# A change to a kernel

A Trainium2 kernel in raw Bass. Each change is traced through the code before it is run; then its result is given, and at the end why.

## The inputs

From the reference program:

~~~python
D_MODEL = 1024
BATCH = 1
SEQ = 512
DEPTH = 1
EPS = 1e-6
D_FF = 2816
FFN_RES_WEIGHT = 0.5
CONV_DIM = D_MODEL
CONV_K = 3
GLA_HEADS = 4
GLA_DK = D_MODEL // 2 // GLA_HEADS
GLA_DV = D_MODEL // GLA_HEADS
GLA_QK = GLA_HEADS * GLA_DK
GLA_V = GLA_HEADS * GLA_DV
GATE_RANK = 16
GATE_TAU = 16.0
CHUNK = 64
IN_SIZES = (CONV_DIM, CONV_DIM, CONV_DIM, GLA_QK, GLA_QK, GLA_V, GATE_RANK, GLA_V, D_MODEL, D_MODEL)
IN_COLS = sum(IN_SIZES)
SPLIT_POINTS = tuple(int(s) for s in np.cumsum(IN_SIZES)[:-1])
GRID_W = 64
NA_HEADS = 8
NA_HEAD_DIM = 64
NA_WIDTH = NA_HEADS * NA_HEAD_DIM
NA_ROWS = 8
NA_COLS = 16
RET_HEADS = 4
RET_QK_DIM = 64
RET_V_DIM = 2 * RET_QK_DIM
RET_QK_WIDTH = RET_HEADS * RET_QK_DIM
RET_V_WIDTH = RET_HEADS * RET_V_DIM
RET_CHUNK = 128
ROPE_BASE = 10000.0
MIX_WIDTH = NA_WIDTH + RET_V_WIDTH
IN_WIDTH = 3 * NA_WIDTH + 2 * RET_QK_WIDTH + 2 * RET_V_WIDTH
D_FF_2 = 4 * D_MODEL
NEG = -1e30
F32 = jnp.float32
_drawn_inputs = setup_inputs
def setup_inputs(seed=0):
    out = dict(first_inputs(seed))
    for name, value in second_inputs(seed + 1).items():
        if name != "x":
            out[name + "_2"] = value
    return out
def setup_inputs(seed=0):
    import zlib
    import numpy as np
    out = dict(_drawn_inputs(seed))
    spreads = {}
    factors = {'norm_ffn1_g': 3.689,
     'gate_b': 3.791,
     'gla_norm_g': 8.0,
     'norm_ffn2_g': 6.05,
     'na_rpb_2': 127.178,
     'ret_norm_gain_2': 18.836,
     'norm_mix_2': 3.119,
     'norm_mlp_2': 9.711,
     'norm_final_2': 19.085}
    for name, (base, spread) in spreads.items():
        noise = np.random.default_rng([zlib.crc32(name.encode()), seed]).standard_normal(out[name].shape)
        drawn = base * np.exp(spread * noise) if base else spread * noise
        out[name] = __import__('jax').numpy.asarray(drawn.astype(out[name].dtype))
    for name, factor in factors.items():
        out[name] = (out[name] * factor).astype(out[name].dtype)
    return out
~~~

## The kernel

This version passes the check below. Parts that the changes do not touch are left out, as marked.

~~~python
from contextlib import ExitStack
import numpy as np
import concourse.bass as bass
from concourse import mybir
ALU = mybir.AluOpType
ACT = mybir.ActivationFunctionType
AX_X = mybir.AxisListType.X
F32 = mybir.dt.float32
F32R = mybir.dt.float32r
I32 = mybir.dt.int32
P = 128
T = 512
D = 1024
KT = D // P
# ... lines 15 to 17 left out
KB = 1024
# ... lines 19 to 32 left out
FG = [(0, 8), (8, 16), (16, 22)]
# ... lines 34 to 42 left out
    def add(self, ins):
        ins.then_inc(self.sem, 1)
        self.n += 1
    def wait(self):
        self.eng.wait_ge(self.sem, self.n)
JS = (7, 5)
# ... lines 49 to 55 stand in the diff
U0 = {}
BANK = []
FREE = []
EV0 = []
EVN = []
PAIR = {}
# ... lines 62 to 72 left out
def _units():
    plan = []
    def add(name, n, k0, k1, banks, pair=False):
        if pair:
            PAIR[len(plan)] = len(PAIR)
        plan.append((name, n, k0, k1, banks))
    def ffn(name, gu, dn, js):
        U0[name] = len(plan)
# ... lines 81 to 86 left out
    def rows(name, count, banks, *inputs):
        U0[name] = len(plan)
        for i in range(count):
            for w in inputs:
                add(w, i, 0, 8, banks)
    def two(name, i):
# ... lines 93 to 95 left out
        U0[name] = len(plan)
        for half in range(halves):
# ... lines 98 to 103 left out
    rows("conv", 8, 3, "w_cc", "w_cu", "w_cb")
    U0["ga"] = len(plan)
    for i in range(0, 8, 2):
        two("w_ga", i)
        add("w_oc", i, 0, 8, 7)
        add("w_oc", i + 1, 0, 8, 7)
    U0["gates"] = len(plan)
# ... lines 111 to 117 stand in the diff
    rows("rot", 2, 2, "w_rq", "w_rk")
    rows("nqk", 4, 2, "w_nq", "w_nk")
    rows("rg", 4, 2, "w_rg")
    rows("out2", 8, 7, "w_out2")
    U0["mlp"] = len(plan)
# ... lines 123 to 153 left out
    for u, (name, n, k0, k1, banks) in enumerate(plan):
# ... lines 155 to 232 left out
NU = len(_plan)
_at, _freed = _counts(_plan)
END = [(_at + i) % 7 for i in range(7)]
# ... lines 236 to 242 stand in the diff
DFIRST = [p for p in DPAIRS if p - 2 not in DPAIRS]
def group_of(p):
    return max(i for i, d in enumerate(DFIRST) if d <= p)
def blocks(u):
    name, n, k0, k1 = UNITS[u]
# ... lines 248 to 263 left out
def build(nc, dr, out):
    at = [int(nc.sbuf_base)]
    def sb(name, shape, dt=F32, off=None):
        nb = 4 * int(np.prod(shape[1:]))
        if off is None:
            off = (at[0] + 31) // 32 * 32
            at[0] = off + nb
        t = nc.alloc_sbuf_tensor_at(name, list(shape), dt, offset=off)
        return t, off
    X, _ = sb("X", [P, KT, T])
    Hhi, oHhi = sb("Hhi", [P, KT, T], F32R)
    Hlo, oHlo = sb("Hlo", [P, KT, T], F32R)
    EBD, _ = sb("EBD", [P, 4, 4, 8])
    Ahi, oAhi = sb("Ahi", [P, KT, T], F32R)
    Alo, oAlo = sb("Alo", [P, KT, T], F32R)
    RAWS, _ = sb("raw", [P, NRAW, 1024])
    WHS, _ = sb("wh", [P, NW, 1024], F32R)
    WLS, _ = sb("wl", [P, NW, 1024], F32R)
# ... lines 282 to 285 left out
    R, _ = sb("R", [P, T])
    SUM1, _ = sb("SUM1", [P, 3, T])
    SUM3, _ = sb("SUM3", [P, 3, T])
    SS, SS2 = SUM1[:, 0, :], SUM1[:, 2, :]
    TMS, _ = sb("tm", [P, NTMP, T + 8])
    TM = [TMS[:, i, :] for i in range(NTMP)]
    TMF = TMS[:, :, :].rearrange("p i n -> p (i n)")
    at[0] += 32
    vec, _ = sb("vec", [P, NVEC])
    gfm, _ = sb("gfm", [P, 8])
    ident, _ = sb("ident", [P, P])
    ones, _ = sb("ones", [P, P])
    st, _ = sb("st", [P, 8, 16])
    rt, _ = sb("rt", [P, 16])
    rt2, _ = sb("rt2", [P, 16])
    small, _ = sb("small", [P, 108])
    M = (at[0] + 31) // 32 * 32 + 128
    VT, _ = sb("VT", [P, 4, D], off=M)
    MC, _ = sb("MC", [P, KT, T], off=M)
    QR, _ = sb("QR", [P, 4, T], off=M + 16 * KB)
    KR, _ = sb("KR", [P, 4, T], off=M + 24 * KB)
    O, _ = sb("O", [P, KT, T], off=M + 16 * KB)
    MGhi, _ = sb("MGhi", [P, KT, T], F32R, off=M + 32 * KB + 64)
    QI, _ = sb("QI", [P, 4, T], off=M + 32 * KB)
    KS, _ = sb("KS", [P, 4, T], off=M + 40 * KB)
    MGlo, _ = sb("MGlo", [P, KT, T], F32R, off=M + 48 * KB + 64)
    MBF, _ = sb("MBF", [P, 8, 256], off=M)
    MThi, _ = sb("MThi", [P, 4, 4, 256], F32R, off=M + 32 * KB)
    MTlo, _ = sb("MTlo", [P, 4, 4, 256], F32R, off=M + 48 * KB)
    KST, _ = sb("KST", [P, T], off=M + 48 * KB)
    ST, _ = sb("ST", [P, T], off=M + 50 * KB)
    STATE, _ = sb("STATE", [P, 4, 256], off=M + 52 * KB)
    QO, _ = sb("QO", [P, 2, 256], off=M + 56 * KB)
    KE, _ = sb("KE", [P, 2, 256], off=M + 58 * KB)
    SCM, _ = sb("SCM", [P, T], off=M + 60 * KB)
    CAU, _ = sb("CAU", [P, T], off=M + 62 * KB)
    OT, _ = sb("OT", [P, 4, D], off=M)
    NQ, _ = sb("NQ", [P, 4, T], off=M)
    NK, _ = sb("NK", [P, 4, T], off=M + 8 * KB)
    VB, _ = sb("VB", [P, 8, T], off=M + 16 * KB)
    RB = [sb(f"RB{i}", [P, 2, BW], off=M + 32 * KB + 2304 * i)[0] for i in range(2)]
    NAM, _ = sb("NAM", [P, 3, 32], off=M + 37 * KB)
    RQ, _ = sb("RQ", [P, 2, T], off=M + 38 * KB)
    RK, _ = sb("RK", [P, 2, T], off=M + 42 * KB)
    RV, _ = sb("RV", [P, 4, T], off=M + 46 * KB)
    NV, _ = sb("NV", [P, 4, T], off=oAhi + 8 * KB)
    ROPE, _ = sb("ROPE", [P, 2, T], off=oAlo + 8 * KB)
    GD, _ = sb("GD", [P, GW], off=oAlo + 12 * KB)
    DG, _ = sb("DG", [P, 4, P], off=M + 54 * KB)
    KFB, _ = sb("KFB", [P, 2, 4, P], off=M + 56 * KB)
    RS, _ = sb("RS", [P, T], off=M + 62 * KB)
# ... lines 337 to 340 left out
    RS2, _ = sb("RS2", [P, T], off=oAlo)
    RS3, _ = sb("RS3", [P, T], off=oAlo + 2 * KB)
    PT2, _ = sb("PT2", [P, T], off=oAhi + 6 * KB)
    XF, _ = sb("XF", [P, P], off=oAlo + 15 * KB)
    XB, _ = sb("XB", [P, P], off=oAlo + 15 * KB + 512)
    YH, _ = sb("YH", [P, 4, T], off=oAhi + 8 * KB)
    BThi, _ = sb("BThi", [P, NP, 4, 256], F32R, off=M)
    BTlo, _ = sb("BTlo", [P, NP, 4, 256], F32R, off=M + 28 * KB)
# ... lines 349 to 354 stand in the diff
    BK = [PS[:, i, :] for i in range(8)]
    TA = [t[:, 0:T] for t in TM] + [SUM3[:, 0, :]]
    RT = [SS, SS2, RS[:, :]]
    G = [RQ[:, 0, :], RQ[:, 1, :], RK[:, 0, :], RK[:, 1, :]]
    RET_S = [SS2, SS, RS2[:, :], RS3[:, :]]
# ... lines 360 to 364 left out
    def f32(ap):
        return ap.bitcast(F32)
    def vc(name, i=0, n=1):
        return vec[:, VECO[name] + i:VECO[name] + i + n]
# ... lines 369 to 380 left out
    def src(u):
        name, n, k0, k1 = UNITS[u]
# ... lines 383 to 393 left out
    LEFT, RIGHT = slice(0, 256), slice(256, 512)
    def layer(u):
        return (u >= U0["glr"]) + (u >= U0["ffn2"]) + (u >= U0["mlp"])
    def sums_of(p):
        odd = PAIR[p] % 2
# ... lines 399 to 425 left out
    def sp_program(sp):
        for n in range(KT):
            sp.dma_start(X[:, n, :], dr["xt"][n]).then_inc(s[f"x{n}"], 16)
# ... lines 429 to 461 left out
    def pool_program(pool):
# ... lines 463 to 495 left out
        for t in range(4):
            pool.tensor_tensor(four(RV[:, t, :]), four(RV[:, t, :]),
                               small[:, 24 + 4 * t:28 + 4 * t].unsqueeze(2).broadcast_to([P, 4, P]),
                               ALU.subtract).then_inc(s["rvc"], 1)
# ... lines 500 to 520 left out
    def act_program(act):
        own = Own(act, s["ao"])
        def hi(u):
            if u >= NU or u == U0["glr"]:
                return
            n = 128 * blocks(u)
            act.wait_ge(s[f"raw{RSL[u]}"], RN[u])
            if WF[u] > 0:
                act.wait_ge(s["pe"], WF[u])
            act.activation(WH[WS[u]][:, 0:n], RAW[RSL[u]][:, 0:n], ACT.Copy).then_inc(s["wh"], 1)
        def pair_hi(p, k):
# ... lines 532 to 538 left out
            act.activation(split(WHF, p, k), part(p, k), ACT.Copy).then_inc(s["wh"], 1)
        def feed(u):
            if u in PAIR:
                pair_hi(u, 0)
            elif u - 1 in PAIR:
                pair_hi(u - 1, 1)
                pair_hi(u - 1, 2)
            else:
                hi(u)
        def tap(p, i):
# ... lines 549 to 552 left out
            act.activation(dst, BK[BANK[p][b]][:, LEFT], ACT.Copy).then_inc(s["tp"], 1)
        def pair_next(u, c):
            if u in PAIR:
# ... lines 556 to 565 stand in the diff
            if n > 2:
# ... lines 567 to 572 stand in the diff
            tap(p, 0)
            pair_hi(p, 4)
            tap(p, 1)
# ... lines 576 to 584 stand in the diff
            else:
                hi(v)
                hi(v + 1)
        def operands(i, kp):
            act.wait_ge(s["bf"], 4 * i + kp + 1)
            dst, blk = (MThi[:, :, kp, :], MBF[:, 0:4, :]) if i == 1 else (BThi[:, :, kp, :], BF[:, 0:NP, :])
            act.activation(dst, blk, ACT.Copy).then_inc(s["bh"], 1)
        def to_h(n, g):
            act.activation(Hhi[:, n, :], X[:, n, :], ACT.Copy, scale=g).then_inc(s["hh"], 1)
        def square(n):
            act.activation(SS if n == 0 else TA[n % 2], X[:, n, :], ACT.Square).then_inc(s["sq"], 1)
        def sums_hi(src, dst):
            act.activation(dst[:, 7, :], src, ACT.Copy).then_inc(s["sh"], 1)
        def rows(c, m, y, t):
            act.wait_ge(s["nm"], c)
            own.add(act.activation(y, m, ACT.Ln))
            own.wait()
            own.add(act.activation(y, y, ACT.Exp, scale=-0.5))
            own.wait()
            act.activation(t, y, ACT.Square).then_inc(s["na"], 1)
# ... lines 605 to 610 left out
        def ffn(f, after):
            def silu(u, j):
                act.wait_ge(s["ev"], EVN[u])
                act.activation(TA[2 + j % 2], TA[j % 2], ACT.Silu).then_inc(s["silu"], 1)
            def pair_a(j, k):
                act.wait_ge(s["ev"], EV0[GU[f, g] + 2 * k] + 4)
                act.activation(Ahi[:, k, :], TA[4 + k % 2], ACT.Copy).then_inc(s["ah"], 1)
            for g, (a, b) in enumerate(FG):
                for j in range(a, min(b, JS[f])):
                    u = GU[f, g] + 2 * (j - a)
                    kp = j - JS[f] + 5
                    if f == 0 and j == 0:
                        hi(3)
                        hi(4)
                        hi(5)
                        norm(1)
# ... lines 627 to 633 stand in the diff
                    if f == 0 and j < 3:
                        hi(6 + j)
                    elif j == JS[f] - 1:
# ... lines 637 to 643 left out
                    act.wait_ge(s["ev"], EVN[u + 1])
                    act.activation(Ahi[:, j - a, :], TA[6 + j % 2], ACT.Copy).then_inc(s["ah"], 1)
# ... lines 646 to 650 left out
                for j in range(first, b):
# ... lines 652 to 665 left out
                        pair_hi(v, 1)
                        pair_hi(v, 2)
                    else:
# ... lines 669 to 675 stand in the diff
                for n in range(KT):
                    u = DN[f, g] + n
                    if u in PAIR:
                        down_pair(u)
                    if u in PAIR or u - 1 in PAIR:
# ... lines 681 to 687 stand in the diff
        def after1(n):
            to_h(n, vc("gm", n))
            square(n)
        def after2(n):
# ... lines 692 to 695 left out
            act.activation(SS2 if n == 0 else TA[2 + n % 2], X[:, n, :], ACT.Square,
                           scale=vc("gf", n)).then_inc(s["sq"], 1)
# ... lines 698 to 705 left out
        def gla_mid(n):
# ... lines 707 to 719 left out
            elif 0 <= (n - 5) // 2 < 4:
                h = (n - 5) // 2
                act.wait_ge(s["od"], 2 * h + 1)
                act.activation(TA[5], O[:, osl(2 * h), :], ACT.Square).then_inc(s["osq"], 1)
                act.wait_ge(s["od"], 2 * h + 2)
                act.activation(TA[6], O[:, osl(2 * h + 1), :], ACT.Square).then_inc(s["osq"], 1)
                act.wait_ge(s["oss"], h + 1)
                sums_hi(TA[5], Hhi)
        def gla_end(n):
            if n % 2 == 0 and 0 <= (n - 2) // 2 < 4:
                h = (n - 2) // 2
                act.wait_ge(s["ktr"], h + 1)
                act.activation(KST[:, 0:3 * P], BK[3 if h % 2 == 0 else 5][:, 0:3 * P], ACT.Copy).then_inc(s["kstc"], 1)
        act.dma_start(RAWS[:, 0:2, 0:256], dr["w_first"][0]).then_inc(s["fd0"], 16)
        act.preload_act_table_set(LN_SET)
        for n in range(KT):
# ... lines 736 to 739 left out
            if n % 2 == 1 and n < 7:
# ... lines 741 to 743 left out
                act.activation(WHS[:, 0:2, c], RAWS[:, 0:2, c], ACT.Copy).then_inc(s["fh"], 1)
        hi(2)
        for n in range(KT):
            if n > 2:
                act.wait_ge(s["ss"], n - 2)
# ... lines 749 to 754 left out
        for i in range(8):
# ... lines 756 to 759 left out
            if i % 4 == 3:
                half = i // 4
# ... lines 762 to 776 left out
        for n in range(32):
# ... lines 778 to 782 left out
            if n >= 8:
                i, j = divmod(n - 8, 3)
                if j == 1:
                    act.wait_ge(s["ev"], EVN[u])
                    act.activation(TA[3], TM[2][:, 0:T], ACT.Copy, scale=vc("cw0", i)).then_inc(s["cvy"], 1)
                if j == 2 and i < 7:
                    act.wait_ge(s["ev"], EVN[u])
                    act.activation(Hhi[:, i, :], TA[1], ACT.Copy).then_inc(s["ah"], 1)
# ... lines 791 to 797 left out
        def second_left(p, func, second):
            act.wait_ge(s["pe"], PEN[p][6])
            act.activation(second[:, LEFT], BK[BANK[p][0]][:, LEFT], func, scale=-1.0).then_inc(s["tz"], 1)
# ... lines 801 to 804 left out
        for i in range(0, 8, 2):
# ... lines 806 to 810 left out
            if i == 0:
                act.wait_ge(s["ev"], EVN[p - 1])
                act.activation(Hhi[:, 7, :], TA[1], ACT.Copy).then_inc(s["ah"], 1)
# ... lines 814 to 821 left out
        for k, (name, i) in enumerate(GATES):
# ... lines 823 to 832 left out
            def gated_hi(r):
                act.wait_ge(s["rgm"], r + 1)
                act.activation(Hhi[:, r, :], TA[5 + r % 2 * 2], ACT.Copy).then_inc(s["ah"], 1)
# ... lines 836 to 851 left out
            elif i > 0:
                act.wait_ge(s["rgm"], i)
            first_row(p, func, first, second)
        second_left(p, func, second)
        for i in range(8):
# ... lines 857 to 868 stand in the diff
        act.dma_start(ROPE[:, :, :], dr["rope"]).then_inc(s["rope"], 16)
        act.dma_start(NAM[:, :, :], dr["nam"]).then_inc(s["nam"], 16)
        for i in range(4):
            u = U0["nv"] + i
            hi(u + 2)
# ... lines 874 to 876 left out
            if i == 3:
                act.wait_ge(s["rt"], 2)
                for t in range(4):
# ... lines 880 to 883 left out
                    act.activation(NV[:, t, :], BK[3 + t][:, :], ACT.Copy, scale=rt[:, t:t + 1]).then_inc(s["nvt"], 1)
        act.preload_act_table_set(LN_SET)
        act.activation(L1, vc("dec", 0, 16), ACT.Exp).then_inc(s["lga"], 1)
# ... lines 887 to 917 left out
        def ret_kv(h):
            kv = four(BK[RB_KV[h]][:, :])
            act.wait_ge(s["rkv"], (1, 2, 4, 3)[h])
            act.activation(SFB[h][0:64, 1, :], kv[0:64, 0, :], ACT.Copy).then_inc(s["rkc"], 1)
            act.activation(SFB[h][64:P, 2, :], kv[64:P, 3, :], ACT.Copy).then_inc(s["rkc"], 1)
        def ret_o(h):
# ... lines 924 to 927 left out
            act.activation(YH[:, h, :], BK[RB_O[h]][:, :], ACT.Copy).then_inc(s["roa"], 1)
            act.activation(RT[RT_Q[h]], BK[RB_O[h]][:, :], ACT.Square).then_inc(s["roa"], 1)
# ... lines 930 to 937 left out
        def na_t(p):
            act.wait_ge(s["nat"], p + 1)
            act.activation(PT[p % 3], BK[5][:, :], ACT.Copy).then_inc(s["ntc"], 1)
# ... lines 941 to 1121 left out
    def dve_program(dve):
        own = Own(dve, s["vo"])
        def lo(u):
            if u >= NU:
                return
            if u == U0["glr"]:
                dve.wait_ge(s[f"raw{RSL[u]}"], RN[u])
                for i, done in enumerate(("wh", "wl")):
                    w, g = (t[:, 128 * i:128 * i + 128].rearrange("p (k n) -> p k n", k=4) for t in (RAW[RSL[u]], KST))
                    dve.tensor_tensor(g, w, vc("gm", 4 * i, 4).unsqueeze(2).broadcast_to([P, 4, 32]),
                                      ALU.mult).then_inc(s[done], 1)
                return
            n = 128 * blocks(u)
            dve.wait_ge(s["wh"], WN[u])
            dve.tensor_tensor(WL[WS[u]][:, 0:n], RAW[RSL[u]][:, 0:n], f32(WH[WS[u]][:, 0:n]),
                              ALU.subtract).then_inc(s["wl"], 1)
        def pair_lo(p, k):
            dve.wait_ge(s["wh"], WN[p][k])
            dve.tensor_tensor(split(WLF, p, k), part(p, k), f32(split(WHF, p, k)), ALU.subtract).then_inc(s["wl"], 1)
# ... lines 1141 to 1155 left out
        def feed(u):
            if u in PAIR:
                total(u, 2)
                pair_lo(u, 0)
            elif u - 1 in PAIR:
                pair_lo(u - 1, 1)
                total(u - 1, 4)
                pair_lo(u - 1, 2)
            else:
                lo(u)
        def normed(i, kp):
# ... lines 1167 to 1169 left out
            elif i > 0:
                dve.wait_ge(s["wl"], WN[max(p for p in PAIR if layer(p) < i)][3])
# ... lines 1172 to 1176 left out
        def sums_of_blocks(i, kp):
            if i == 1:
                t1, t2, t3, t4, b11, b12, b21, b22 = (MBF[:, c, :] for c in range(8))
            else:
                b11, t1, t2, b21, t3, b22, t4, b12 = (BF[:, c, :] for c in range(8))
# ... lines 1182 to 1187 left out
            dve.scalar_tensor_tensor(out=t4, in0=t2, scalar=-1.0, in1=b21, op0=ALU.mult,
                                     op1=ALU.subtract).then_inc(s["bf"], 1)
        def low_blocks(i, kp):
            dve.wait_ge(s["bh"], 4 * i + kp + 1)
            if i == 1:
                dve.tensor_tensor(MTlo[:, :, kp, :], MBF[:, 0:4, :], f32(MThi[:, :, kp, :]),
                                  ALU.subtract).then_inc(s["bl"], 1)
            else:
                dve.tensor_tensor(BTlo[:, :, kp, :], BF[:, 0:NP, :], f32(BThi[:, :, kp, :]),
                                  ALU.subtract).then_inc(s["bl"], 1)
        def build(step):
# ... lines 1199 to 1201 left out
            elif what == "sums":
                sums_of_blocks(3, kp)
            else:
                low_blocks(3, kp)
        def merge(p, i, dst):
            b, c, t, kept = ((2, 3, 1, TA[0][:, LEFT]), (0, 4, 2, TA[0][:, RIGHT]), (1, 5, 3, TA[1][:, LEFT]))[i]
# ... lines 1208 to 1224 stand in the diff
            own.add(dve.tensor_tensor(left[:, 0, :], first_of(g, 2 * kp)[:, LEFT], right, ALU.subtract))
            last = dve.tensor_tensor(left[:, 1, :], middle, right, ALU.subtract)
            if kp == 3:
                last.then_inc(s["tf"], 1)
            else:
                own.add(last)
        def squares_middle(g, kp):
            t1, t2, t4 = (TF[:, kp, i, :] for i in (0, 3, 1))
            own.wait()
            own.add(dve.scalar_tensor_tensor(out=t2, in0=t1, scalar=-1.0, in1=t2, op0=ALU.mult, op1=ALU.subtract))
            own.wait()
            last = dve.scalar_tensor_tensor(out=t4, in0=t2, scalar=-1.0, in1=t4, op0=ALU.mult, op1=ALU.subtract)
            if kp == 3:
                last.then_inc(s["tf"], 1)
            else:
# ... lines 1240 to 1251 stand in the diff
            dve.wait_ge(s["pe"], PEN[p][6])
            dve.scalar_tensor_tensor(out=X[:, n, LEFT], in0=BK[BANK[p][0]][:, LEFT], scalar=-scale,
                                     in1=X[:, n, LEFT], op0=ALU.mult, op1=ALU.add).then_inc(s["ev"], 1)
        def closed(n):
            dve.wait_ge(s["sq"], 48 + n + 1)
# ... lines 1257 to 1262 stand in the diff
            if p not in DFIRST:
                down_last(p - 2, scale)
            pair_lo(p, 3)
            if lows and p in DFIRST:
                lows(2)
            pair_lo(p, 4)
            if v in PAIR:
                total(v, 2)
                pair_lo(v, 0)
            dve.wait_ge(s["ev"], EV0[p])
            merge(p, 0, TA[2][:, LEFT])
            if lows and p in DFIRST:
                lows(3)
            merge(p, 1, TA[1][:, RIGHT])
            dve.wait_ge(s["ev"], EV0[p] + 2)
            own.add(dve.scalar_tensor_tensor(out=X[:, n + 1, RIGHT], in0=TA[1][:, RIGHT], scalar=-scale,
# ... lines 1279 to 1284 stand in the diff
            else:
                lo(v)
            merge(p, 2, TA[2][:, RIGHT])
            dve.wait_ge(s["ev"], EV0[p] + 3)
            own.add(dve.scalar_tensor_tensor(out=X[:, n, :], in0=TA[2], scalar=scale, in1=X[:, n, :],
                                             op0=ALU.mult, op1=ALU.add))
            if v in PAIR:
                pair_lo(v, 2)
            else:
# ... lines 1294 to 1299 stand in the diff
            dve.wait_ge(s["hh"], base + n + 1)
            dve.scalar_tensor_tensor(out=Hlo[:, n, :], in0=X[:, n, :], scalar=g, in1=f32(Hhi[:, n, :]),
                                     op0=ALU.mult, op1=ALU.subtract).then_inc(s["hl"], 1)
        def add_square(n, sq, ss):
            dve.wait_ge(s["sq"], sq + n + 1)
            if n > 0:
                dve.wait_ge(s["ss"], ss + n - 1)
                dve.tensor_tensor(SS, SS, TA[n % 2], ALU.add).then_inc(s["ss"], 1)
        def sums_lo(n, src, hi, lo):
            dve.wait_ge(s["sh"], n)
            dve.tensor_tensor(lo[:, 7, :], src, f32(hi[:, 7, :]), ALU.subtract).then_inc(s["sl"], 1)
# ... lines 1311 to 1318 left out
        def norm(c, r, u=None):
# ... lines 1320 to 1322 left out
            newton(c, TA[6], TA[7], TA[8])(R[:, :]).then_inc(s["r"], 1)
            dve.wait_ge(s["r"], r)
        def root(c, dst, src):
            m, sq, y, t = (st[:, i, 0:4] for i in range(4))
# ... lines 1327 to 1335 left out
        def spread(r):
            dve.wait_ge(s["rrow"], r // 2)
            dve.tensor_copy(R[:, :], BK[7][:, :]).then_inc(s["r"], 1)
            dve.wait_ge(s["r"], r)
        def times_r(u, dst):
            dve.wait_ge(s["pe"], PEN[u])
            dve.tensor_tensor(dst, BK[BANK[u]][:, :], R[:, :], ALU.mult).then_inc(s["ev"], 1)
        def add_x(u, n):
            dve.wait_ge(s["pe"], PEN[u])
            dve.tensor_tensor(X[:, n, :], BK[BANK[u]][:, :], X[:, n, :], ALU.add).then_inc(s["ev"], 1)
        def h_lo(base, j, src):
            dve.wait_ge(s["ah"], base + j + 1)
            dve.tensor_tensor(Hlo[:, j, :], src, f32(Hhi[:, j, :]), ALU.subtract).then_inc(s["al"], 1)
        def a_lo(base, j, src):
            dve.wait_ge(s["ah"], base + j + 1)
            dve.tensor_tensor(Alo[:, j, :], src, f32(Ahi[:, j, :]), ALU.subtract).then_inc(s["al"], 1)
        def ffn(f, after, sums):
            def product(p, j):
# ... lines 1354 to 1360 left out
                dve.scalar_tensor_tensor(out=dst[:, LEFT], in0=BK[BANK[p][0]][:, LEFT], scalar=-1.0,
                                         in1=TA[3][:, LEFT], op0=ALU.mult, op1=ALU.mult).then_inc(s["ev"], 1)
            def turned(i):
                if i in (2, 4, 6):
                    turned_ends(i // 2 - 1)
# ... lines 1366 to 1372 stand in the diff
                    kp = j - JS[f] + 5
                    if f == 0 and j == 0:
                        lo(3)
                        lo(4)
# ... lines 1377 to 1383 stand in the diff
                        low_blocks(2 * f, kp - 1)
                    elif kp == 0:
                        normed(2 * f, kp)
                    dve.wait_ge(s["silu"], f * FT + j + 1)
                    own.add(dve.tensor_tensor(TA[4 + j % 2], TA[2 + j % 2], R[:, :], ALU.mult))
# ... lines 1389 to 1411 left out
                    dve.wait_ge(s["ev"], EVN[u + 1])
# ... lines 1413 to 1441 left out
                for n in range(KT):
# ... lines 1443 to 1448 left out
                        a_lo(38 * f + a, b - 1 - a, TA[4 + (b - 1) % 2])
                    feed(u + 2)
                    if g == 1 and n == 0:
# ... lines 1452 to 1458 stand in the diff
                    if g == 2:
                        if n > 0:
                            sums(n - 1)
                        dve.wait_ge(s["ev"], EVN[u])
                        after(n)
            sums(KT - 1)
# ... lines 1465 to 1470 left out
        def sums2(n):
            dve.wait_ge(s["sq"], 24 + 2 * n + 2)
            if n > 0:
                dve.wait_ge(s["ss"], 21 + 2 * n - 2)
                dve.tensor_tensor(SS, SS, TA[n % 2], ALU.add).then_inc(s["ss"], 1)
                dve.tensor_tensor(SS2, SS2, TA[2 + n % 2], ALU.add).then_inc(s["ss"], 1)
        def gate(h):
            z, e1, m = TA[h % 2], TA[2 + h % 2], TA[4 + h % 2]
            dve.wait_ge(s["gp"], h + 1)
            dve.tensor_scalar(z, BK[7][:, :], vc("gb", h), None, ALU.add).then_inc(s["gz"], 1)
# ... lines 1481 to 1484 left out
        def decays(h):
            b3 = chunks(KS[:, h, :])
            own.wait()
            dve.tensor_tensor(chunks(TA[0]), b3, b3[:, :, 31:32].broadcast_to([P, 8, C64]),
                              ALU.subtract).then_inc(s["dd"], 1)
            dve.tensor_tensor(chunks(TA[3]), b3[:, :, 63:64].broadcast_to([P, 8, C64]), b3,
                              ALU.subtract).then_inc(s["dd"], 1)
# ... lines 1492 to 1495 left out
        def evac_q(u, h):
# ... lines 1497 to 1501 left out
            dve.wait_ge(s["ev"], EVN[u])
# ... lines 1503 to 1505 left out
            dve.tensor_tensor(chunks(QI[:, h, :]), chunks(QR[:, h, :]),
                              EBD[:, h, 2, :].unsqueeze(2).broadcast_to([P, 8, C64]), ALU.mult).then_inc(s["qd"], 1)
        def evac_k(u, h):
# ... lines 1509 to 1515 left out
            dve.wait_ge(s["ev"], EVN[u])
# ... lines 1517 to 1568 left out
                dve.tensor_copy(TA[0], ps).then_inc(s["ev"], 1)
# ... lines 1570 to 1575 left out
                dve.tensor_tensor(u2[:, 2:T + 2], ps, TA[0], ALU.mult).then_inc(s["ev"], 1)
# ... lines 1577 to 1585 left out
                dve.tensor_tensor(TA[1], ps, TA[3], ALU.mult).then_inc(s["ev"], 1)
# ... lines 1587 to 1617 left out
                dve.tensor_tensor(KR[:, 3, :], BK[BANK[u]][:, :], R[:, :], ALU.mult).then_inc(s["ev"], 1)
# ... lines 1619 to 1669 left out
                dve.tensor_tensor(MC[:, i + r, :], BK[BANK[u]][:, :], TA[3 + r], ALU.mult).then_inc(s["ev"], 1)
# ... lines 1671 to 1714 left out
        for i in range(8):
            u = U0["og"] + i
            lo(u + 2)
            dve.wait_ge(s["pe"], PEN[u])
# ... lines 1719 to 1732 stand in the diff
            lo(U0["nv"] + i + 2)
            if i == 1:
                r1, r2, q, m = (rt2[:, 4 * c:4 * c + 4] for c in range(4))
# ... lines 1736 to 2047 left out
    def pe_program(pe):
        def unit(u, hi, lo, ready="", base=0, mid=None):
            halves = u + 1 in PAIR and layer(u) != 1
            nb = blocks(u)
            ps, wh, wl = BK[BANK[u]][:, :], WH[WS[u]], WL[WS[u]]
            pe.wait_ge(s["wl"], WN[u])
            if FREE[u] is not None:
                pe.wait_ge(s[FREE[u][0]], FREE[u][1])
            for k in range(nb):
                c = slice(column(u, k) * P, column(u, k) * P + P)
                if k == nb // 2 and mid:
                    mid()
                if ready and base + k >= 0:
                    pe.wait_ge(s[ready], base + k + 1)
                if halves and k == nb - 1:
                    for t in (LEFT, RIGHT):
                        pe.matmul(ps[:, t], wh[:, c], hi[:, k, t], start=False, stop=False)
                        pe.matmul(ps[:, t], wh[:, c], lo[:, k, t], start=False, stop=False)
                        last = pe.matmul(ps[:, t], wl[:, c], hi[:, k, t], start=False, stop=(t == RIGHT))
                    continue
                pe.matmul(ps, wh[:, c], hi[:, k, :], start=(k == 0), stop=False)
                pe.matmul(ps, wh[:, c], lo[:, k, :], start=False, stop=False)
                last = pe.matmul(ps, wl[:, c], hi[:, k, :], start=False, stop=(k == nb - 1))
            last.then_inc(s["pe"], 1)
        def wide(name, half, free, steps, between=None):
# ... lines 2073 to 2094 left out
        def split_sum(hi, lo):
            one = ones[:, :].bitcast(F32R)
            pe.matmul(BK[7][:, :], one, hi, start=True, stop=False)
            pe.matmul(BK[7][:, :], one, lo, start=False, stop=True).then_inc(s["nsum"], 1)
# ... lines 2099 to 2117 left out
                    if k == 7:
                        last.then_inc(s["pe"], 1)
        def block(p, c, kp):
# ... lines 2121 to 2128 stand in the diff
            if c in (0, 3, 5):
                k, half = {0: (kp, LEFT), 3: (kp + 4, LEFT), 5: (kp + 4, RIGHT)}[c]
                return Ahi[:, k, half], Alo[:, k, half]
            i = (1, 2, 4, 6).index(c)
            return MThi[:, i, kp, :], MTlo[:, i, kp, :]
        def pair(p):
            first = PREVP[p] is None or layer(PREVP[p]) < layer(p)
            for c, b in enumerate((0, 1, 0, 2, 0, 1, 0)):
                pe.wait_ge(s["wl"], WN[p][STEP[c]])
                if c in (0, 1, 3):
                    pe.wait_ge(s[FREE[p][b][0]], FREE[p][b][1])
                elif c in (2, 4):
                    pe.wait_ge(s["tp"], 3 * PAIR[p] + c - 1)
                elif c == 6:
                    pe.wait_ge(s["ev"], EV0[p] + 2)
                ps = BK[BANK[p][b]][:, LEFT]
                whi, wlo = WHP[WS[p][c]], WLP[WS[p][c]]
                new = c in (0, 1, 3)
                for kp in range(4):
                    w = slice(kp * P, kp * P + P)
                    bhi, blo = block(p, c, kp)
                    if first and c == 0:
                        pe.wait_ge(s["bl"], 4 * layer(p) + kp + 1)
                    if p in DFIRST and c == 1 and layer(p) < 3:
                        pe.wait_ge(s["tl"], 4 * group_of(p) + kp + 1)
                    elif p in DFIRST and c in (1, 2, 4, 6) and kp == 0 and layer(p) == 3:
                        pe.wait_ge(s["tl"], 4 * group_of(p) + (1, 2, 4, 6).index(c) + 1)
                    pe.matmul(ps, whi[:, w], bhi, start=(new and kp == 0), stop=False, skip_group_check=not new)
                    pe.matmul(ps, whi[:, w], blo, start=False, stop=False, skip_group_check=not new)
                    last = pe.matmul(ps, wlo[:, w], bhi, start=False, stop=(kp == 3),
                                     skip_group_check=not new)
                last.then_inc(s["pe"], 1)
        def ffn(f, ready):
            for g, (a, b) in enumerate(FG):
                for j in range(a, b):
# ... lines 2164 to 2168 left out
                    elif f == 0 and j == 1:
                        unit(u, Hhi, Hlo)
                        pe.wait_ge(s["ss"], 7)
# ... lines 2172 to 2322 left out
        for i in range(0, 8, 2):
# ... lines 2324 to 2327 left out
            else:
                unit(u + 2, Hhi, Hlo)
            unit(u + 3, Hhi, Hlo)
        for i in range(8):
            pair(U0["gates"] + 2 * i)
        unit(U0["og"], Hhi, Hlo, "al", 30)
# ... lines 2334 to 2341 stand in the diff
        def ret_k(hp):
            if hp == 0:
                pe.wait_ge(s["rot"], 2)
# ... lines 2345 to 2390 left out
        def na_s(p):
            hp = p // 4
            k3 = NK[:, hp, :].rearrange("p (r c) -> p r c", c=64)
            pe.wait_ge(s["ev"], EVN[U0["nqk"] + 2 * hp + 1])
# ... lines 2395 to 2529 left out
        pe.wait_ge(s["ex"], KT)
# ... lines 2531 to 2545 left out
        pe.wait_ge(s["ex"], KT + 1)
# ... lines 2547 to 2569 left out
def _tiles(w):
    k, n = w.shape
    return np.ascontiguousarray(w.reshape(k // P, P, n // P, P).transpose(2, 1, 0, 3))
def _mixed(t, groups):
    for k in groups:
        t[:, :, k:k + 8] = t[:, :, [k, k + 2, k + 4, k + 6, k + 1, k + 3, k + 5, k + 7]]
    return t
# ... lines 2577 to 2581 left out
def _layout(a):
# ... lines 2583 to 2587 left out
    m["w_d1"] = _mixed(_tiles(a["ffn1_w_down"][0]), [FG[1][0]])
    m["w_gu2"] = _tiles(a["ffn2_w_gu"][0])
    m["w_d2"] = _mixed(_tiles(a["ffn2_w_down"][0]), [FG[1][0]])
# ... lines 2591 to 2594 left out
    for name, n in sizes:
        part = w[:, o:o + n]
        o += n
        if name == "glr":
            part = np.concatenate([part, np.zeros((D, 32 - n), f)], axis=1)
            m["w_glr"] = np.ascontiguousarray(part.reshape(1, KT, P, 32).transpose(0, 2, 1, 3))
        else:
# ... lines 2602 to 2608 stand in the diff
        part = w[:, o:o + n]
        o += n
        m["w_" + name] = _wide(part) if name in ("nv", "rv") else _tiles(part)
    m["w_out2"] = _tiles(a["w_out_2"][0])
    m["w_up"] = _tiles(a["w_up_2"][0])
    m["w_dn"] = _mixed(_tiles(a["w_down_2"][0]), [8 * g for g in MIXED])
# ... lines 2615 to 2634 left out
def _constants():
# ... lines 2636 to 2644 left out
    for p, cb in enumerate((0, 1, 3)):
        col = 16 * cb + qj
        key = [0, 8, 24, 32][cb] + kj
        lo = np.clip(col - 8, 0, 48)
# ... lines 2649 to 2670 left out
~~~

## The check

Each version is built for the chip and then run in the instruction-level simulator with its race detector on. The run must end, and the outputs must be finite and agree with the reference within bounds. A version can fail by a data race, a semaphore race, a deadlock, NaN or inf, wrong values, a read of memory that it has not written, or a refusal by the build. The simulator fills memory that was never written with NaN and refuses most reads of bytes that still belong to an earlier tile. The race detector takes semaphore waits and drains, with what follows from them, as order. Queue order serves between TensorE's matmuls and transposes, except in the row-tile case below; on another engine it does not order a compute instruction's write after an earlier compute instruction's read, whatever the distance. It also counts as data races, when nothing orders them, two engines on one PSUM bank and 32-partition quadrant, reads included; two matmuls from different row tiles of one tiling mode into one bank and quadrant; and two Pool instructions in which different Q7 cores both read or both write the same 16 partitions, the cores being counted from each operand's start partition. A wait on an engine's compute instruction covers its earlier compute instructions. Most reads of SBUF or PSUM bytes last written under another tensor's name are refused, padding included.

## Change 1, to the kernel above

~~~diff
--- before.py
+++ after.py
@@ -49,7 +49,7 @@
 NP = 7
 STEP = (0, 1, 1, 2, 3, 3, 4)
 NS = 5
-DOWN = ("w_d1", "w_d2", "w_dn")
+DOWN = ("w_d1", "w_d2", "w_dn", "w_o")
 MIXED = (1, 2, 3)
 GATES = [(name, i) for half in (0, 4) for name in ("w_r", "w_gb") for i in (half, half + 2)]
 UNITS = []
@@ -111,7 +111,9 @@
     for name, i in GATES:
         two(name, i)
     rows("og", 8, 7, "w_og")
-    rows("o", 8, 7, "w_o")
+    U0["o"] = len(plan)
+    for n in range(KT):
+        add("w_o", n, 0, 8, 7, n in (2, 4, 6))
     ffn("ffn2", "w_gu2", "w_d2", JS[1])
     wide("nv", "w_nv", 1)
     wide("rv", "w_rv", 1)
@@ -236,7 +238,9 @@
 END_FREE = [FREE[NU - 1] if i == 0 else _freed[b] for i, b in enumerate(END)]
 def interleaved(u):
     name, n, k0, k1 = UNITS[u]
-    return name in DOWN and k1 - k0 == 8 and (k0 // 8 in MIXED if name == "w_dn" else k0 == FG[1][0])
+    if name in ("w_d1", "w_d2"):
+        return k0 == FG[1][0]
+    return name == "w_o" or name == "w_dn" and k0 // 8 in MIXED
 def column(u, k):
     return k // 2 + k % 2 * 4 if interleaved(u) else k
 DPAIRS = [p for p in sorted(PAIR) if UNITS[p][0] in DOWN]
@@ -349,6 +353,9 @@
     BF, _ = sb("BF", [P, NP + 1, 256], off=M + 56 * KB)
     THhi, _ = sb("THhi", [P, 4, 4, 256], F32R, off=oHhi + 448)
     THlo, _ = sb("THlo", [P, 4, 4, 256], F32R, off=oHlo + 448)
+    OThi, _ = sb("OThi", [P, 4, 4, 256], F32R, off=oAhi - 64)
+    OTlo, _ = sb("OTlo", [P, 4, 4, 256], F32R, off=oAlo - 64)
+    OTF, _ = sb("OTF", [P, 4, 4, 256], off=oAlo - 64)
     TF, _ = sb("TF", [P, 4, 4, 256], off=oHlo + 448)
     assert M + 64 * KB <= 229376 and M % 512 == 64, M
     PS = nc.alloc_psum_tensor("ps", [P, 8, 512], F32)
@@ -556,10 +563,11 @@
                 pair_hi(u, c)
         def turned_hi(i, kp):
             act.wait_ge(s["tf"], 4 * i + kp + 1)
-            act.activation(THhi[:, kp, :, :], TF[:, kp, :, :], ACT.Copy).then_inc(s["th"], 1)
+            hi, full = (OThi, OTF) if i == 1 else (THhi, TF)
+            act.activation(hi[:, kp, :, :], full[:, kp, :, :], ACT.Copy).then_inc(s["th"], 1)
         def squares_hi(g, c):
             i = (0, 3, 2, 1)[c]
-            act.wait_ge(s["tf"], 6 + 2 * g + 1 + (c % 2))
+            act.wait_ge(s["tf"], 10 + 2 * g + 1 + (c % 2))
             act.activation(THhi[:, :, i, :], TF[:, :, i, :], ACT.Copy).then_inc(s["th"], 1)
         def closing(n):
             act.wait_ge(s["ev"], EVN[MLP_DN[3] + n])
@@ -567,6 +575,12 @@
                 act.wait_ge(s["ss"], 42 + n - 2)
             act.activation(R[:, :] if n == 0 else TA[6 + n % 2], X[:, n, :], ACT.Square).then_inc(s["sq"], 1)
             act.activation(X[:, n, :], X[:, n, :], ACT.Copy, scale=vc("gf2", n)).then_inc(s["ex"], 1)
+        def normed_row(n):
+            act.wait_ge(s["ev"], EVN[U0["o"] + n])
+            to_h(n, vc("g2", n))
+            if n > 2:
+                act.wait_ge(s["ss"], 14 + n - 2)
+            act.activation(R[:, :] if n == 0 else TA[6 + n % 2], X[:, n, :], ACT.Square).then_inc(s["sq"], 1)
         def down_pair(p, g=0):
             v, n = p + 2, UNITS[p][1]
             pair_hi(p, 3)
@@ -576,9 +590,13 @@
             pair_next(v, 0)
             if g == 3:
                 closing(n - 2)
+            if layer(p) == 1:
+                normed_row(n - 2)
             tap(p, 2)
             if g == 3:
                 closing(n - 1)
+            if layer(p) == 1:
+                normed_row(n - 1)
             if v in PAIR:
                 pair_hi(v, 1)
                 pair_hi(v, 2)
@@ -627,7 +645,7 @@
                     elif j == 0:
                         hi(u + 2)
                         act.wait_ge(s["ss"], 21)
-                        sums_hi(SS, Ahi)
+                        sums_hi(R[:, :], Ahi)
                         hi(u + 3)
                         norm(6)
                     silu(u, j)
@@ -669,7 +687,7 @@
                         hi(v)
                         hi(v + 1)
                     if g == 1 and j - a in (4, 6):
-                        turned_hi(f, (j - a) // 2 - 2)
+                        turned_hi(2 * f, (j - a) // 2 - 2)
                     act.wait_ge(s["ev"], EV0[p] + 3)
                     act.activation(TA[3], TA[2], ACT.Silu).then_inc(s["silu"], 1)
                 pair_a(b - 1, b - 1 - a)
@@ -681,7 +699,7 @@
                         continue
                     feed(u + 2)
                     if g == 1:
-                        turned_hi(f, 2 + n)
+                        turned_hi(2 * f, 2 + n)
                     if g == 2:
                         act.wait_ge(s["ev"], EVN[u])
                         after(n)
@@ -857,12 +875,18 @@
             hi(U0["og"] + i + 2)
             act.wait_ge(s["mgm"], i + 1)
             act.activation(MGhi[:, i, :], TA[2 + i % 2], ACT.Copy).then_inc(s["mgh"], 1)
+            if i in (2, 4, 6):
+                turned_hi(1, i // 2 - 1)
         for n in range(KT):
             u = U0["o"] + n
-            hi(u + 2)
-            act.wait_ge(s["ev"], EVN[u])
-            to_h(n, vc("g2", n))
-            square(n)
+            if u in PAIR:
+                down_pair(u)
+            elif u - 1 not in PAIR:
+                if n == 0:
+                    turned_hi(1, 3)
+                feed(u + 2)
+        normed_row(6)
+        normed_row(7)
         ffn(1, after2)
         act.wait_ge(s["pe"], PEN[LAST2])
         act.dma_start(GD[:, :], dr["gd"]).then_inc(s["gd"], 16)
@@ -1208,17 +1232,17 @@
             dve.wait_ge(s["pe"], PEN[p][c])
             dve.wait_ge(s["tp"], 3 * PAIR[p] + t)
             dve.tensor_tensor(dst, BK[BANK[p][b]][:, LEFT], kept, ALU.add).then_inc(s["ev"], 1)
-        def turned_ends(kp):
-            e = TA[4][:, RIGHT].unsqueeze(1).broadcast_to([P, 2, 256])
-            two = TMF[:, 4 * (T + 8):4 * (T + 8) + 2 * (T + 264)].rearrange("p (i n) -> p i n", i=2)[:, :, LEFT]
-            own.add(dve.tensor_tensor(TF[:, kp, 0:4:2, :], two, e, ALU.subtract))
-        def turned_middle(kp):
-            t1, t2, t4 = (TF[:, kp, i, :] for i in (0, 3, 1))
-            own.wait()
-            own.add(dve.scalar_tensor_tensor(out=t2, in0=t1, scalar=-1.0, in1=TA[5][:, RIGHT], op0=ALU.mult,
+        def turned_ends(kp, full=TF, i=4):
+            e = TA[i][:, RIGHT].unsqueeze(1).broadcast_to([P, 2, 256])
+            two = TMF[:, i * (T + 8):i * (T + 8) + 2 * (T + 264)].rearrange("p (i n) -> p i n", i=2)[:, :, LEFT]
+            own.add(dve.tensor_tensor(full[:, kp, 0:4:2, :], two, e, ALU.subtract))
+        def turned_middle(kp, full=TF, odd=5):
+            t1, t2, t4 = (full[:, kp, i, :] for i in (0, 3, 1))
+            own.wait()
+            own.add(dve.scalar_tensor_tensor(out=t2, in0=t1, scalar=-1.0, in1=TA[odd][:, RIGHT], op0=ALU.mult,
                                              op1=ALU.subtract))
             own.wait()
-            dve.scalar_tensor_tensor(out=t4, in0=t2, scalar=-1.0, in1=TA[5][:, LEFT], op0=ALU.mult,
+            dve.scalar_tensor_tensor(out=t4, in0=t2, scalar=-1.0, in1=TA[odd][:, LEFT], op0=ALU.mult,
                                      op1=ALU.subtract).then_inc(s["tf"], 1)
         def squares_ends(g, kp):
             left, middle, right = TF[:, kp, 0:4:2, :], TF[:, kp, 3, :], first_of(g, 2 * kp)[:, RIGHT]
@@ -1240,12 +1264,13 @@
                 own.add(last)
         def squares_lo(g, c):
             i = (0, 3, 2, 1)[c]
-            dve.wait_ge(s["th"], 4 * (1 + g) + c + 1)
+            dve.wait_ge(s["th"], 4 * (2 + g) + c + 1)
             dve.tensor_tensor(THlo[:, :, i, :], TF[:, :, i, :], f32(THhi[:, :, i, :]),
                               ALU.subtract).then_inc(s["tl"], 1)
         def turned_lo(i, kp):
             dve.wait_ge(s["th"], 4 * i + kp + 1)
-            dve.tensor_tensor(THlo[:, kp, :, :], TF[:, kp, :, :], f32(THhi[:, kp, :, :]),
+            lo, hi, full = (OTlo, OThi, OTF) if i == 1 else (THlo, THhi, TF)
+            dve.tensor_tensor(lo[:, kp, :, :], full[:, kp, :, :], f32(hi[:, kp, :, :]),
                               ALU.subtract).then_inc(s["tl"], 1)
         def down_last(p, scale):
             n = UNITS[p][1] + 1
@@ -1257,6 +1282,12 @@
             if n > 0:
                 if n > 1:
                     dve.wait_ge(s["ss"], 42 + n - 1)
+                dve.tensor_tensor(R[:, :], R[:, :], TA[6 + n % 2], ALU.add).then_inc(s["ss"], 1)
+        def normed_row(n):
+            to_h(16, n, vc("g2", n))
+            dve.wait_ge(s["sq"], 16 + n + 1)
+            if n > 0:
+                dve.wait_ge(s["ss"], 14 + n - 1)
                 dve.tensor_tensor(R[:, :], R[:, :], TA[6 + n % 2], ALU.add).then_inc(s["ss"], 1)
         def down_pair(p, scale, lows=None, g=0):
             n, v = UNITS[p][1], p + 2
@@ -1279,6 +1310,8 @@
                                              in1=X[:, n + 1, RIGHT], op0=ALU.mult, op1=ALU.add))
             if g == 3:
                 closed(n - 2)
+            if layer(p) == 1:
+                normed_row(n - 2)
             if v in PAIR:
                 pair_lo(v, 1)
                 total(v, 4)
@@ -1294,6 +1327,8 @@
                 lo(v + 1)
             if g == 3:
                 closed(n - 1)
+            if layer(p) == 1:
+                normed_row(n - 1)
             if v not in DPAIRS:
                 down_last(p, scale)
         def to_h(base, n, g):
@@ -1366,7 +1401,7 @@
                 if i in (3, 5, 7):
                     turned_middle(i // 2 - 1)
                 if i in (5, 7):
-                    turned_lo(f, i // 2 - 2)
+                    turned_lo(2 * f, i // 2 - 2)
             for g, (a, b) in enumerate(FG):
                 for j in range(a, min(b, JS[f])):
                     u = GU[f, g] + 2 * (j - a)
@@ -1377,7 +1412,7 @@
                         norm(1, 1, 5)
                     elif j == 0:
                         lo(u + 2)
-                        sums_lo(5, SS, Ahi, Alo)
+                        sums_lo(5, R[:, :], Ahi, Alo)
                         norm(6, 3, u + 3)
                     times_r(u, TA[j % 2])
                     if kp > 0:
@@ -1452,7 +1487,7 @@
                         turned_ends(3)
                         turned_middle(3)
                     if g == 1:
-                        turned_lo(f, 2 + n)
+                        turned_lo(2 * f, 2 + n)
                     dve.wait_ge(s["pe"], PEN[u])
                     dve.scalar_tensor_tensor(out=X[:, n, :], in0=BK[BANK[u]][:, :], scalar=0.5, in1=X[:, n, :],
                                              op0=ALU.mult, op1=ALU.add).then_inc(s["ev"], 1)
@@ -1719,14 +1754,25 @@
             dve.tensor_tensor(TA[i % 2], BK[BANK[u]][:, :], O[:, osl(i), :], ALU.mult).then_inc(s["ev"], 1)
             dve.wait_ge(s["ev"], EVN[u])
             dve.tensor_tensor(TA[2 + i % 2], TA[i % 2], MC[:, i, :], ALU.add).then_inc(s["mgm"], 1)
+            if i % 2 == 1:
+                turned_ends(i // 2, OTF, 2)
             dve.wait_ge(s["mgh"], i + 1)
             dve.tensor_tensor(MGlo[:, i, :], TA[2 + i % 2], f32(MGhi[:, i, :]), ALU.subtract).then_inc(s["mgl"], 1)
+            if i % 2 == 1:
+                turned_middle(i // 2, OTF, 3)
+            if i in (3, 5, 7):
+                turned_lo(1, i // 2 - 1)
         for n in range(KT):
             u = U0["o"] + n
-            lo(u + 2)
-            add_x(u, n)
-            to_h(16, n, vc("g2", n))
-            add_square(n, 16, 14)
+            if u in PAIR:
+                down_pair(u, 1.0)
+            elif u - 1 not in PAIR:
+                feed(u + 2)
+                if n == 0:
+                    turned_lo(1, 3)
+                add_x(u, n)
+        normed_row(6)
+        normed_row(7)
         dve.tensor_tensor(gfm[:, :], vc("gf", 0, 8), vc("gm2", 0, 8), ALU.mult).then_inc(s["gfx"], 1)
         ffn(1, after2, sums2)
         for i in range(4):
@@ -2121,8 +2167,12 @@
             if p in DPAIRS:
                 if c in (0, 3, 5):
                     k, half = {0: (2 * kp, LEFT), 3: (2 * kp + 1, LEFT), 5: (2 * kp + 1, RIGHT)}[c]
+                    if layer(p) == 1:
+                        return MGhi[:, k, half], MGlo[:, k, half]
                     return Ahi[:, k, half], Alo[:, k, half]
                 i = (1, 6, 4, 2).index(c)
+                if layer(p) == 1:
+                    return OThi[:, kp, i, :], OTlo[:, kp, i, :]
                 return THhi[:, kp, i, :], THlo[:, kp, i, :]
             if layer(p) != 1:
                 return BThi[:, c, kp, :], BTlo[:, c, kp, :]
@@ -2334,8 +2384,9 @@
         for i in range(1, 8):
             unit(U0["og"] + i, Hhi, Hlo)
         unit(U0["o"], MGhi, MGlo, "mgl", 0)
-        for n in range(1, KT):
-            unit(U0["o"] + n, MGhi, MGlo)
+        unit(U0["o"] + 1, MGhi, MGlo)
+        for n in (2, 4, 6):
+            pair(U0["o"] + n)
         ffn(1, "hl")
         wide("nv", 0, nv_free, nv_steps)
         wide("rv", 0, rv_free, rv_steps)
@@ -2602,7 +2653,7 @@
             m["w_" + name] = _wide(part) if name == "v" else _tiles(part)
     m["w_oc"] = _tiles(a["w_out_conv"][0])
     m["w_og"] = _tiles(a["w_out_gla"][0])
-    m["w_o"] = _tiles(a["w_o"][0])
+    m["w_o"] = _mixed(_tiles(a["w_o"][0]), [0])
     w = a["w_in_2"][0]
     o = 0
     for name, n in [("nq", 512), ("nk", 512), ("nv", 512), ("rq", 256), ("rk", 256), ("rv", 512), ("rg", 512)]:
~~~

### Trace

1. Hunks in order.
 - `DOWN` gains `"w_o"`, so `DPAIRS`, `DFIRST` and `group_of` gain a group.
 - The plan: o units 2, 4, 6 become pairs.
 - `interleaved` and `_mixed(..., [0])`: w_o block order.
 - New tensors `OThi` at `oAhi - 64`, `OTlo` and `OTF` at `oAlo - 64`, 16 KiB each.
 - ACT: `turned_hi` picks buffers by group; `squares_hi` tf base 6 to 10; new `normed_row`; `down_pair` calls it; `sums_hi(R)`; `turned_hi(2 * f, ..)`; the og and o loops.
 - DVE: `turned_ends`/`turned_middle` take a destination and a TA index; `squares_lo` base; `turned_lo`; `normed_row`; `down_pair`; the og and o loops.
 - PE: `block` returns MG or OT operands in layer 1; the o loop runs `pair`.

2. Group counters. `DFIRST` needs `p - 2 not in DPAIRS`: o+2 has o+0 before it, so it opens a group. Groups: ffn1 0, o 1, ffn2 2, mlp 3 to 5. tf is raised four times per turned group, so 12 before the squares. `10 + 2 * g + 1 + (c % 2)` at g = 1 gives 13 and 14, right. `4 * (2 + g) + c + 1` gives 13 to 16 on th, right. ffn2 uses `2 * f` = 2, so 9 to 12. PE waits `4 * group_of(p) + kp + 1` on tl, 5 to 8 for o. The counts agree.

3. The addresses. `EBD` is 4*4*8*4 = 512 bytes, just below `Ahi`. OThi takes EBD's last 64 bytes and Ahi up to its last 64. OTlo takes that last 64 and Alo less 64. The two do not overlap. Are EBD or Ahi/Alo still read? The printed EBD read is in `evac_q`, in the gated attention; the gate pairs read Ahi/Alo in layer 1. DVE's first OTF write, at og i = 1, follows `dve.wait_ge(s["pe"], PEN[u])`, and PE issues all gate pairs before og. TensorE matmuls complete in order, so those PE reads are over. OTF and OTlo share bytes elementwise, and `turned_lo` reads OTF before it leaves OTlo there, which PE then reads under that name.

4. Operand mapping. `turned_ends(i // 2, OTF, 2)`: TMF starts at 2*520 = 1040, and the second block is at 1040 + 776 = 1816 = 3*520 + 256. So `two` is TA[2] LEFT and TA[3] RIGHT, and `e` is TA[2] RIGHT. This is the shape used with TA[4], TA[5]. At odd i, TA[2] holds row i-1 and TA[3] row i, as `TA[2 + i % 2]` says. The values are the intended ones, provided TA[3] has landed.

5. Has it landed? The og loop at i = 1 runs on DVE:
 `dve.wait_ge(s["ev"], EVN[u])`
 `dve.tensor_tensor(TA[2 + i % 2], TA[i % 2], MC[:, i, :], ALU.add).then_inc(s["mgm"], 1)` writes TA[3], mgm = 2.
 `turned_ends(1 // 2, OTF, 2)` reads TA[2] LEFT and RIGHT and TA[3] RIGHT.
 `dve.wait_ge(s["mgh"], i + 1)` comes only afterwards.
 The printed body of `turned_ends` has three lines: two views, then `own.add(dve.tensor_tensor(...))`. It holds no wait.

6. Which wait might cover the TA[3] write? The ev wait precedes it and covers the TA[1] product and VectorE's earlier compute instructions, not this write. No DVE wait on mgm is printed in this loop; `mgh` 2 would follow from it through ACT, but stands after the read. `own` counts vo, and the mgm writer is not in it. For TA[2], row 0, `mgh` 1 was waited for at i = 0, so that half is ordered. The RIGHT half of TA[3] is not.

7. Does queue order help? The Trainium skill's VectorE page says the per-instruction drain does not make a same-engine read after write safe, and that the tail of a tile just written is read stale when no semaphore lies between. Here the reader is the very next VectorE instruction, and it wants the tail half. The check takes only semaphore waits and drains as order outside TensorE. The surrounding code respects this: the ev wait separates the product from the add, and `turned_middle` has `own.wait()` before each dependent step.

8. Other trips. At i = 3 TA[3] is row 3, with mgm = 4 just issued and `mgh` 4 not yet waited for; i = 5 and i = 7 are the same. So four unordered pairs, on every schedule. `turned_middle(i // 2, OTF, 3)` stands after the `mgh` wait, so its TA[3] reads are ordered. Its own.wait also covers the `turned_ends` write.

9. Slot reuse of TA[2], TA[3]. At i = 2 the add into TA[2] follows the wait on ev from a later DVE instruction, which covers the earlier `turned_ends` and `turned_middle` reads. ACT's read of TA[2] for row 0 is covered by `mgh` 1. This closes.

10. ACT and DVE handshakes. ACT at i = 2 does `turned_hi(1, 0)`, waiting for tf 5, raised by DVE at i = 1 after mgh 2, which ACT raised earlier. DVE's `turned_lo(1, 0)` at i = 3 waits for th 5. kp 3 goes at n = 0 on both sides. No cycle here.

11. `normed_row`. sq base 16 and ss base 14 with eight squares and seven adds end at ss 21, as `act.wait_ge(s["ss"], 21)` expects. ACT at n = 3 waits for ss 15, raised by the n = 1 add, before rewriting TA[7]. The o pairs' taps and merges use TA[0] to TA[2], so TA[6], TA[7] and R do not clash. DVE's `sums_lo(5, R, ...)` waits for sh before norm rewrites R. `sums_hi` overwrites Ahi[:, 7], over OThi's end, after ss 21, which follows `down_last` waiting on `PEN[p][6]`. These close.

12. PE side. `first` is false for o+2, because the previous pair, a gate, is also in layer 1. `unit(U0["o"], MGhi, MGlo, "mgl", 0)` waits for all eight mgl, so `block` may read MG; c = 1 waits for tl 5 to 8 per kp. The index (1, 6, 4, 2) matches slots 0, 1, 2, 3. `halves` is off in layer 1. The bank and ev accounting is in left-out plan lines and stays open.

13. Weighing. The counters, buffers and handshakes printed are consistent. One fault is certain in the instruction stream: `turned_ends` reads TA[3] RIGHT right behind the VectorE write of it, first at og i = 1, with the covering `mgh` wait one line too late. It precedes the o pairs, so it is met first. The forecast is a data race.

Verdict before the run: it fails with a data race (chance of passing: 10 in 100).

### Result

The version failed with a data race.

~~~text
RaceCondition: Single-core race (core 0)
READ(tm_61) without proper synchronization with prior op WRITE(tm_61) which is DVE instruction #816, but this READ is only synchronized with DVE instructions through #815.
Prior Instruction I-6379 : DVE TensorTensor wait:S[s_ev]>=183 out=[dt.float32@tm_61_set+1560:[[4160, 128], [1, 512]]] in=[dt.float32@tm_61_set+520:[[4160, 128], [1, 512]], dt.float32@MC_71_set+512:[[4096, 128], [1, 512]]] op=AluOpType.add  update:S[s_mgm]++1
Current Instruction I-6380 : DVE TensorTensor out=[dt.float32@OTF_126_set:[[4096, 128], [512, 2], [1, 256]]] in=[dt.float32@tm_61_set+1040:[[4160, 128], [776, 2], [1, 256]], dt.float32@tm_61_set+1296:[[4160, 128], [0, 2], [1, 256]]] op=AluOpType.subtract  update:S[s_vo]++1
~~~

## Trying a fix

Steps 5 to 8 found it: write #816 is the `mgm` add into TA[3] (offset 1560), and I-6380 is `turned_ends` reading from 1040 and 1296, synchronized only through #815. The repair puts the `mgh` wait between them, so it goes ahead of the call.

~~~diff
--- before.py
+++ after.py
@@ -1755,7 +1755,7 @@
             dve.wait_ge(s["ev"], EVN[u])
             dve.tensor_tensor(TA[2 + i % 2], TA[i % 2], MC[:, i, :], ALU.add).then_inc(s["mgm"], 1)
+            dve.wait_ge(s["mgh"], i + 1)
             if i % 2 == 1:
                 turned_ends(i // 2, OTF, 2)
-            dve.wait_ge(s["mgh"], i + 1)
             dve.tensor_tensor(MGlo[:, i, :], TA[2 + i % 2], f32(MGhi[:, i, :]), ALU.subtract).then_inc(s["mgl"], 1)
             if i % 2 == 1:
~~~

ACT raises `mgh` only after waiting for `mgm` i + 1, so all four TA[3] reads become ordered behind their writes. No count changes, and ACT's `MGhi` step does not depend on `turned_ends`, so no cycle arises. `turned_middle` still waits on `own`. The risk is a second fault hidden so far: the bank, ev or slot accounting of the new o pairs rests on left-out lines. A pass is more likely than not. Chance of passing: 71 in 100.

The patched version passed the check.

The run confirms that the race at og `i = 1` is gone and that the forecast's risk, a second fault behind it in the bank, ev or slot accounting, did not show; the patched version was not run on a chip. The patch cures the fault. It gives up only the freedom of `turned_ends` to run while ACT makes `MGhi`. The call could also stand after the `MGlo` subtraction, just ahead of `turned_middle`.

## Why change 1 failed

The deciding rule is in the statement of the check: off TensorE, only semaphore waits and drains, with what follows from them, count as order. Before the change, the next VectorE read of this sum was the `MGlo` subtraction, and it stood behind the `mgh` wait.

A chip is at risk too. The Trainium skill's VectorE page says its DRAIN does not make a same-engine read after write safe, and gives measured stale reads of the tail of a tile just written. This kernel's case was not run on a chip.

The trace in hindsight. The forecast was right. Steps 5 to 7 decided it, and they hold: they name the pair that the message prints, the missing wait and the rule. Step 8's further trips, `i` = 3, 5 and 7, were not reported, since the run stopped at the first, but the same code order holds there. Step 12's "`first` is false" rests on `PREVP`, whose assignment is left out, and its bank and ev accounting was left open. The patched version keeps those lines unchanged and passed in the simulator. Step 3's view that EBD is no longer needed rests on the one printed read.

To carry over. When an added read is placed behind the write of its input on the same engine, TensorE aside, look between the two for a drain or for a semaphore wait that follows from that write; a wait one line after the read, or one placed before the write, does not cover it.
